# A change to a kernel

A Trainium2 kernel in Tile. Each change is traced through the code before it is run; then its result is given, and at the end why.

## The inputs

From the reference program:

~~~python
D_MODEL = 1024
BATCH = 1
SEQ = 1024
DEPTH = 1
MEM_LEN = 256
BRANCH_WIDTH = 512
N_BRANCHES = 5
GDN_HEADS = 4
GDN_HEAD_DIM = 128
GDN_CONV = 4
GDN_CHUNK = 64
CONF_WIDTH = 31
SWA_Q_HEADS = 8
SWA_KV_HEADS = 2
SWA_HEAD_DIM = 64
WINDOW = 128
REL_BUCKETS = 32
REL_MAX_DIST = 128
LRU_BLOCKS = 8
LRU_BLOCK_W = BRANCH_WIDTH // LRU_BLOCKS
LRU_CONV = 4
LRU_C = 8.0
XATTN_HEADS = 4
XATTN_HEAD_DIM = BRANCH_WIDTH // XATTN_HEADS
NORM_EPS = 1e-6
SPLIT_SIZES = (3 * BRANCH_WIDTH, BRANCH_WIDTH, GDN_HEADS, GDN_HEADS,
               2 * BRANCH_WIDTH, BRANCH_WIDTH,
               SWA_Q_HEADS * SWA_HEAD_DIM, 2 * SWA_KV_HEADS * SWA_HEAD_DIM, BRANCH_WIDTH,
               BRANCH_WIDTH, BRANCH_WIDTH,
               XATTN_HEADS * XATTN_HEAD_DIM, BRANCH_WIDTH,
               N_BRANCHES * D_MODEL)
IN_COLS = sum(SPLIT_SIZES)
_first_inputs = first_inputs
DEPTH_2 = 2
HEAD_DIM = 128
EPS = 1e-6
ROPE_THETA = 500000.0
ROT_DIM = HEAD_DIM // 4
N_MEM = 256
def setup_inputs(seed=0):
    out = dict(first_inputs(seed))
    for name, value in second_inputs(seed + 1).items():
        if name != "x":
            out[name + "_2"] = value
    return out
def setup_inputs(seed=0):
    import zlib
    import numpy as np
    out = dict(_drawn_inputs(seed))
    spreads = {}
    factors = {}
    for name, (base, spread) in spreads.items():
        noise = np.random.default_rng([zlib.crc32(name.encode()), seed]).standard_normal(out[name].shape)
        drawn = base * np.exp(spread * noise) if base else spread * noise
        out[name] = __import__('jax').numpy.asarray(drawn.astype(out[name].dtype))
    for name, factor in factors.items():
        out[name] = (out[name] * factor).astype(out[name].dtype)
    return out
~~~

## The kernel

This version passes the check below. Parts that the changes do not touch are left out, as marked.

~~~python
import math
from contextlib import ExitStack, contextmanager
from itertools import islice
import numpy as np
import concourse.bass as bass
import concourse.tile as tile
from concourse import mybir
from concourse._compat import with_exitstack
F32 = mybir.dt.float32
R32 = mybir.dt.float32r
I32 = mybir.dt.int32
AF = mybir.ActivationFunctionType
OP = mybir.AluOpType
# ... lines 14 to 23 left out
def _cols_block1():
# ... lines 25 to 44 left out
    put("gates", range(6920, 12040))
    return np.array(seq), o
_COLS, CH = _cols_block1()
# ... lines 48 to 102 left out
    same = (i[:, None] // 64) == (i[None, :] // 64)
# ... lines 104 to 132 left out
def layout(i):
    i = {k: np.asarray(v) for k, v in i.items()}
    w_in = i["w_in"][0]
    br = i["w_br"][0].copy()
    br[2] = br[2][_PAIR]
    a = {
        "x": i["x"][0], "mem": i["mem"][0], "mem2": i["mem_2"][0],
        "w_in": _chunks(w_in[:, _COLS]),
        "w_ab": np.ascontiguousarray(w_in[:, 2048:2056].reshape(8, 128, 8).transpose(1, 0, 2)),
# ... lines 142 to 149 left out
        "odd_w_in": _chunks(np.delete(i["odd_w_in_2"][0], np.s_[1024:2048], 1)),
        "odd_w_v": _row_parts(i["odd_w_in_2"][0][:, 1024:2048]),
        "odd_w_out": i["odd_w_out_2"][0],
        "w_pool": np.ascontiguousarray(i["even_w_pool_2"][0].transpose(1, 0, 2)),
        "ws": np.ascontiguousarray(i["odd_w_s_2"][0].transpose(2, 0, 1)),
# ... lines 155 to 161 left out
def weave(*gens, rates=()):
    live = [[0.0, i, g, rates[i] if i < len(rates) else 1.0] for i, g in enumerate(gens)]
    while live:
        e = min(live)
        try:
            c = next(e[2])
        except StopIteration:
            live.remove(e)
            continue
        e[0] += c / e[3]
        yield c / len(live)
def chain(*gens):
    for g in gens:
        yield from g
def run(gen):
    for _ in gen:
        pass
NRES = CO["onehot"][0]
class Kernel:
    def __init__(self, ctx, tc, I, O):
        self.ctx, self.tc, self.nc, self.I, self.O = ctx, tc, tc.nc, I, O
# ... lines 183 to 185 left out
        self.wp = pool("wp", 2)
        self.up = pool("up", 40)
        self.sp = pool("sp", 2)
        self.pj = pool("pj", 3, space=PSUM)
        self.ps = pool("ps", 5, space=PSUM)
        self.dp = pool("dp", 1, space=DRAM)
        self.ux = None
# ... lines 193 to 202 left out
        nc, I = self.nc, self.I
# ... lines 204 to 211 left out
    def B(self, ch):
        return self.prm[:, ch:ch + 1]
    def HB(self, ch):
        return self.hprm[:, ch:ch + 1]
    def u(self, name="u", dt=F32):
        return self.up.tile([128, 512], dt, name=name, tag="u")
    def x(self, name="x", dt=F32):
        return self.ux.tile([128, 512], dt, name=name, tag="x") if self.ux else self.u(name, dt)
    @contextmanager
    def phase(self, wide=1056, **pools):
        with ExitStack() as ctx:
            self.ux = None
            for n, b in pools.items():
                p = ctx.enter_context(self.tc.tile_pool(name=n, bufs=1 if n == "y" else b, reuse_waits="tile"))
                if n == "y":
                    self.y = p.tile([128, b, 1024], F32, name="ybig")
                else:
                    setattr(self, n, p)
            self.wide = wide
            yield
    def big(self, name="w4", n=1024, dt=F32):
        t = self.w4.tile([128, self.wide], dt, name=name, tag="w4")
        return t[:, :n]
    def pjt(self):
        return self.pj.tile([128, 512], F32, name="pj", tag="pj")
    def pst(self):
        return self.ps.tile([128, 512], F32, name="ps", tag="ps")
    def dram(self, name, shape):
        return self.dp.tile(list(shape), F32, name=name, tag=name)
    def small(self, name, n, bufs=2):
        return self.sp.tile([128, n], F32, name=name, tag=name, bufs=bufs)
    def rsqrt(self, out, v, n):
        V = self.nc.vector
# ... lines 245 to 247 left out
        V.tensor_scalar(y.bitcast(I32), v.bitcast(I32), 1, None, op0=OP.arith_shift_right)
# ... lines 249 to 254 left out
        V = self.nc.vector
# ... lines 256 to 262 left out
        V.tensor_scalar(yi, a.bitcast(I32), 1, None, op0=OP.arith_shift_right)
# ... lines 264 to 267 left out
    def split(self, hi, lo, src, scale=1.0, eng=None):
# ... lines 269 to 277 left out
        raw = self.wp.tile([128, 1024], F32, name="raw", tag="raw")[:, :n]
# ... lines 279 to 282 left out
            hi = self.wp.tile([128, 1024], R32, name="whi", tag="whi")[:, :n]
            lo = self.wp.tile([128, 1024], R32, name="wlo", tag="wlo")[:, :n]
        self.split(hi, lo, raw, eng=nc.gpsimd)
        return hi, lo
    def mm3(self, o, w, xs, h, kc):
# ... lines 288 to 290 left out
        for k in range(kc):
            xh, xl = xs[k][0][h], xs[k][1][h]
            sl = slice(k * 128, (k + 1) * 128)
            for p, (a, b) in enumerate(((hi, xh), (hi, xl), (lo, xh))):
# ... lines 295 to 301 left out
    def proj(self, ap, xs, use, kc=8):
        yield from self.turn()
        w = self.first.pop(ap.offset, None) if ap.tensor.name == self.I["w_in"].tensor.name else None
        w = w or self.load_w(ap, kc * 128)
        for h in range(2):
            p = self.pjt()
            yield from self.mm3(p, w, xs, h, kc)
            use(h, p)
        self.busy = False
    def proj_rows(self, w, xs, rows):
        nc = self.nc
        for c in range(w.shape[0]):
            yield from self.turn()
            ws = [self.load_w(w[c, kk], big=c % 2 == 1) for kk in range(2)]
            for t2 in range(4):
                p = self.pjt()
                for j in range(2):
                    o = p[:, j * 256:(j + 1) * 256]
                    h, sl = t2 // 2, slice((t2 % 2 * 2 + j) * 128, (t2 % 2 * 2 + j + 1) * 128)
                    for k in range(8):
                        wh, wl = (x[:, k % 4 * 256:(k % 4 + 1) * 256] for x in ws[k // 4])
                        xh, xl = xs[k][0][h][:, sl], xs[k][1][h][:, sl]
                        for n, (a, b) in enumerate(((xh, wh), (xl, wh), (xh, wl))):
# ... lines 325 to 331 stand in the diff
            self.busy = False
    def row_ss(self, ss, src, scale=1.0):
        junk = self.sp.tile([128, 1024], mybir.dt.bfloat16, name="junk", tag="junk", bufs=1)
        self.nc.scalar.activation(junk[:, :src.shape[-1]], src, AF.Square, scale=scale, accum_out=ss)
    def rstd(self, out, ss, n, dim, scale=1.0):
        v = self.small("rstd_v", 64)[:, :n]
        self.nc.vector.tensor_scalar(v, ss, scale / dim, EPS, op0=OP.mult, op1=OP.add)
        self.rsqrt(out, v, n)
    def rows_to_h(self, rows, g, xs, half):
        nc = self.nc
        for k in range(8):
            p = self.pst()
            for t in range(4):
                nc.tensor.transpose(p[:, t * 128:(t + 1) * 128], rows[t][:, k * 128:(k + 1) * 128], self.ident)
# ... lines 346 to 349 left out
    def norm_x(self, src, g, first):
        nc = self.nc
        xs = [([], []) for _ in range(8)]
        rows = [self.big("xrow") for _ in range(8)]
        ss8, r8 = self.small("ss8", 8, bufs=1), self.small("r8", 8, bufs=1)
        def fetch(*ts):
            for t in ts:
                nc.sync.dma_start(rows[t], src[t * 128:(t + 1) * 128, :])
# ... lines 358 to 365 left out
        for half in range(2):
            if half == 0:
                ps = [self.pst() for _ in range(5)] + [self.pjt() for _ in range(3)]
            for t in range(4):
                x = rows[half * 4 + t]
# ... lines 371 to 377 left out
            if half:
                self.rows_to_h(rows[4:], g, xs, half)
# ... lines 380 to 386 left out
    def mem_norm(self, src, g, xs, tile, part):
        nc = self.nc
        rows = []
        ss, pr, r = self.small("ssm", 2), self.small("ssp", 4), self.small("rm", 2)
        for t in range(2):
            row = [tile() for _ in range(2)]
# ... lines 393 to 396 left out
            rows.append(row)
        self.rstd(r, ss, 2, 1024)
        for t in range(2):
            for h in range(2):
                nc.vector.tensor_scalar(rows[t][h], rows[t][h], r[:, t:t + 1], None, op0=OP.mult)
        yield 1.0
        for k in range(0, 8, 2):
            p = self.pst()
            hi, lo = part(), part()
            for j in range(2):
                for t in range(2):
                    nc.tensor.transpose(p[:, j * 256 + t * 128:j * 256 + (t + 1) * 128],
                                        rows[t][k // 4][:, (k % 4 + j) * 128:(k % 4 + j + 1) * 128], self.ident)
                sl = slice(j * 256, (j + 1) * 256)
# ... lines 411 to 413 left out
    def mem_kv(self, xs, ws):
        nc = self.nc
        for name, w in ws.items():
            out = self.dram(name, (4, 128, 512))
            self.kv[name] = out
# ... lines 419 to 441 left out
    def mem_attn_head(self, q, kv, h, out):
        nc = self.nc
        V, A, T = nc.vector, nc.scalar, nc.tensor
        t = self.x("ma_kv")
        nc.sync.dma_start(t, kv[h])
# ... lines 447 to 453 left out
        for g in range(4):
            den, mx, rd = (self.small(f"ma_{n}", 2, bufs=3) for n in ("den", "mx", "rd"))
            p = self.pst()
            for j in range(2):
                sl = slice((g % 2 * 2 + j) * 128, (g % 2 * 2 + j + 1) * 128)
                for n, (o, a, b) in enumerate(mm(p[:, j * 256:(j + 1) * 256], [x[:, sl] for x in q[g // 2]],
# ... lines 460 to 464 left out
            for j in range(2):
                A.activation(e[:, j * 256:(j + 1) * 256], p[:, j * 256:(j + 1) * 256], AF.Exp, scale=sc,
                             bias=mx[:, j:j + 1], accum_out=den[:, j:j + 1])
# ... lines 468 to 481 left out
            for m in range(2):
                sv, sp = slice(256 + m * 128, 256 + (m + 1) * 128), slice(m * 256, (m + 1) * 256)
                for n, (o, a, b) in enumerate(mm(po[:, (g % 2) * 256:(g % 2 + 1) * 256], (kvh[:, sv], kvl[:, sv]),
                                                 [x[:, sp] for x in pT])):
                    T.matmul(o, a, b, start=m == 0 and n == 0, stop=m == 1 and n == 2)
            if g % 2:
                sl = slice((g // 2) * 512, (g // 2 + 1) * 512)
                V.tensor_tensor(out[:, sl], out[:, sl], po, op=OP.mult)
            yield 1.5
    def gate_z(self, zap, xs, o, y, bias=None):
        nc = self.nc
        def use(h, z):
            sl = slice(h * 512, (h + 1) * 512)
            t, w = self.x("zt"), self.x("zw")
            if bias is None:
                nc.scalar.activation(t, z, AF.Tanh, scale=0.5)
                nc.vector.tensor_tensor(w, z, o[:, sl], op=OP.mult)
            else:
                nc.scalar.activation(t, z, AF.Tanh, scale=0.5, bias=self.HB(bias))
                nc.vector.scalar_tensor_tensor(w, z, self.B(bias), o[:, sl], op0=OP.add, op1=OP.mult)
            nc.vector.scalar_tensor_tensor(y[:, sl], t, 1.0, w, op0=OP.add, op1=OP.mult)
        yield from self.proj(zap, xs, use)
    def silu2(self, zap, xs, out, bias=None):
        nc = self.nc
        def use(h, z):
            sl = slice(h * 512, (h + 1) * 512)
            t = self.x("zt")
            if bias is None:
                nc.scalar.activation(t, z, AF.Tanh, scale=0.5)
            else:
                nc.scalar.activation(t, z, AF.Tanh, scale=0.5, bias=self.HB(bias))
                nc.scalar.activation(out[:, sl], z, AF.Identity, bias=self.B(bias))
            nc.vector.scalar_tensor_tensor(out[:, sl], t, 1.0, z if bias is None else out[:, sl], op0=OP.add,
                                           op1=OP.mult)
        yield from self.proj(zap, xs, use)
    def evac(self, dst, ch=None, scale=1.0):
        def use(h, p):
            d = dst[:, h * 512:(h + 1) * 512]
            if ch is None:
                self.nc.scalar.activation(d, p, AF.Copy, scale=scale)
            elif scale == 1.0:
                self.nc.scalar.activation(d, p, AF.Identity, bias=self.B(ch))
            else:
                assert scale == 0.5
                self.nc.scalar.activation(d, p, AF.Identity, scale=scale, bias=self.HB(ch))
        return use
    def evac_split(self, ch=None):
        nc = self.nc
        q = [(t[:, :512], t[:, 512:]) for t in (self.big("q_hl", dt=R32) for _ in range(2))]
        def use(h, p):
            hi, lo = q[h]
            if ch is None:
                self.split(hi, lo, p)
                return
            nc.scalar.activation(hi, p, AF.Identity, bias=self.B(ch))
            nc.vector.scalar_tensor_tensor(lo, p, self.B(ch), hi.bitcast(F32), op0=OP.add, op1=OP.subtract)
        return q, use
    def branch_e(self, xs, name, ys):
        nc = self.nc
        mkv = self.kv[name]
        W_ = self.I["w_in"]
        prev = None
        for h in range(5):
            gens = []
            if h < 4:
                o = self.big("eo")
                cq, cz = CH["e_q"] + h, CH["e_z"] + h
                q, use = self.evac_split(cq)
                gens.append(chain(self.proj(W_[cq], xs, use), self.silu2(W_[cz], xs, o, cz)))
            if prev is not None:
                gens.append(self.mem_attn_head(prev[0], mkv, h - 1, prev[1]))
            yield from weave(*gens, rates=(1.0, 0.501))
# ... lines 554 to 557 left out
        V, nc = self.nc.vector, self.nc
# ... lines 559 to 561 left out
        V.tensor_tensor(a, a, x, op=OP.min)
        nc.scalar.activation(e, a, AF.Exp)
        V.tensor_scalar(z, e, 2.0, None, op0=OP.add)
        V.reciprocal(z, z)
        V.tensor_tensor(z, z, e, op=OP.mult)
        V.tensor_tensor(q, z, z, op=OP.mult)
# ... lines 568 to 570 left out
        V.scalar_tensor_tensor(a, a, 2.0, z, op0=OP.add, op1=OP.mult)
        V.scalar_tensor_tensor(out, x, 0.0, a, op0=OP.max, op1=OP.add)
    def conv(self, out, src, taps, w, bias=None):
        V = self.nc.vector
        if bias is None:
            V.tensor_scalar(out, src[:, :1024], w[:, 0:1], None, op0=OP.mult)
        else:
            V.tensor_scalar(out, src[:, :1024], w[:, 0:1], bias, op0=OP.mult, op1=OP.add)
# ... lines 579 to 581 left out
    def branch_d(self, xs, ys):
        nc = self.nc
        V, A = nc.vector, nc.scalar
        W_ = self.I["w_in"]
# ... lines 586 to 594 left out
        def rec(c, cb, y):
            w = self.x("d_w")
            nc.gpsimd.memset(w[:, :256], 0.0)
            for n, name in enumerate(("d_w_a", "d_w_x")):
# ... lines 599 to 604 left out
            for h in range(2):
                sl = slice(h * 512, (h + 1) * 512)
# ... lines 607 to 610 left out
                A.activation(t, pr, AF.Tanh, scale=0.5, bias=hb[:, c:c + 1])
                A.activation(b, pi, AF.Tanh, scale=0.5, bias=hb[:, 4 + c:5 + c])
                A.activation(a, t, AF.Exp, scale=hc[:, c:c + 1], bias=hc[:, c:c + 1])
                A.activation(th, t, AF.Tanh, scale=hc[:, 4 + c:5 + c], bias=hc[:, 4 + c:5 + c])
# ... lines 615 to 638 left out
    def branch_b_conv(self, xs, rows):
        nc = self.nc
        A, T = nc.scalar, nc.tensor
        V = nc.vector
        W_ = self.I["w_in"]
# ... lines 644 to 657 left out
        for c in range(5):
            gens = []
            if c < 4:
# ... lines 661 to 663 left out
                def use(h, p, buf=buf, cb_=cb_):
                    t = self.x("b_t")
                    A.activation(t, p, AF.Tanh, scale=0.5, bias=self.HB(cb_))
                    sl = slice(30 + h * 512, 30 + (h + 1) * 512)
                    V.scalar_tensor_tensor(buf[:, sl], t, 1.0, buf[:, sl], op0=OP.add, op1=OP.mult)
# ... lines 669 to 674 left out
    def branch_b(self, xs):
        nc = self.nc
        V, A = nc.vector, nc.scalar
# ... lines 678 to 686 left out
        for half in range(2):
            rows = []
            for j in range(4):
                t = half * 4 + j
                if j % 2 == 0:
                    pair = self.big("b_row")
# ... lines 693 to 723 left out
    def branch_c(self, xs, ys):
        nc = self.nc
        V, A, T = nc.vector, nc.scalar, nc.tensor
        W_ = self.I["w_in"]
# ... lines 728 to 758 left out
        def attn(j, q, o):
# ... lines 760 to 762 left out
            for bp in range(4):
# ... lines 764 to 784 left out
                for hh in range(2):
                    hd = j + 4 * hh
                    A.activation(es[:, 2 * hh:2 * hh + 2], nm[:, 2 * hh:2 * hh + 2], AF.Exp,
                                 bias=self.P("c_sinks", hd))
# ... lines 789 to 838 left out
    def gsm(self, name, n, bufs=2):
        return self.gp.tile([128, n], F32, name=name, tag=name, bufs=bufs)
    def a_gates(self, xs):
        nc = self.nc
        V, A, T = nc.vector, nc.scalar, nc.tensor
        raw = self.big("a_wab")
# ... lines 845 to 849 left out
        for h in range(2):
            p = self.pjt()
            yield from self.mm3(p, (hi, lo), xs, h, 8)
            A.activation(ab[:8, h * 512:(h + 1) * 512], p[:8], AF.Identity, bias=self.P("b_ab")[:8])
# ... lines 854 to 861 left out
        A.activation(bv, ba[:, 0:4], AF.Tanh, scale=0.5)
        V.tensor_scalar(beta, beta, 0.5, 0.5, op0=OP.mult, op1=OP.add)
# ... lines 864 to 877 left out
        for n, c in enumerate(("ubd", "blk", "e0", "e1")):
# ... lines 879 to 890 left out
        dbt = self.dram("a_bt", (32, 128))
# ... lines 892 to 896 left out
    def a_qkv(self, xs):
        nc = self.nc
        V, A, T = nc.vector, nc.scalar, nc.tensor
        self.a_fm = self.dram("a_fm", (4, 2, 128, 1024))
        self.a_rows = self.dram("a_rows", (4, 128, 2, 1024))
        ss = self.gsm("a_ss", 64, bufs=1)
        def post(h, w, cb):
# ... lines 904 to 906 left out
            for hf in range(2):
                sl = slice(hf * 512, (hf + 1) * 512)
                t = self.u("a_t")
                A.activation(t, y[:, sl], AF.Tanh, scale=0.5)
# ... lines 911 to 928 left out
        for n in range(13):
# ... lines 930 to 932 left out
            if n < 12:
                h, w = divmod(n, 3)
                ch = CH["a_qkv"] + w * 4 + h
                cb = self.big("a_cb", 1027)
                nc.gpsimd.memset(cb[:, :3], 0.0)
                gens.append(self.proj(self.I["w_in"][ch], xs, self.evac(cb[:, 3:], ch)))
            if prev is not None:
                gens.append(post(*prev))
            yield from weave(*gens, rates=(1.0, 1.201))
            prev = (h, w, cb)
        r = self.gsm("a_rq", 64, bufs=1)
        V.tensor_scalar(ss, ss, EPS, None, op0=OP.add)
# ... lines 945 to 956 left out
        self.a_sc = self.dram("a_sc", (4, 4, 1024))
# ... lines 958 to 967 left out
    def a_stage1(self):
        nc = self.nc
        V, A, T, P = nc.vector, nc.scalar, nc.tensor, nc.gpsimd
        G = self.ag["G"]
        self.a_ll = self.dram("a_ll", (4, 128, 1024))
        self.a_rec = self.dram("a_rec", (4, 128, 2, 1024))
        self.a_sys = self.dram("a_sys", (32, 4, 32, 32))
        for h in range(4):
            ll = self.big("a_ll")
            for hf in range(2):
                sl = slice(hf * 512, (hf + 1) * 512)
# ... lines 979 to 981 left out
                for n, t in enumerate((sk, sq, qd, dt)):
# ... lines 983 to 987 left out
                for j in range(4):
                    ts = slice(j * 128, (j + 1) * 128)
# ... lines 990 to 995 left out
                for x, p in ((k, pk), (q, pq)):
                    for j in range(4):
                        ts = slice(j * 128, (j + 1) * 128)
# ... lines 999 to 1005 left out
            for b in range(4):
                r = slice(b * 32, (b + 1) * 32)
# ... lines 1008 to 1010 left out
    def a_solve(self):
        nc = self.nc
        V = nc.vector
        L = self.big("a_L")
        nc.sync.dma_start(L, self.a_sys.rearrange("u b j i -> (u b) (j i)"))
        nb = self.ag["nb"]
        Lv = L.rearrange("p (j i) -> p j i", j=32)
# ... lines 1018 to 1031 left out
        self.a_T = self.dram("a_T", (2, 32, 4, 32, 32))
        for n, x in enumerate((X, XT)):
            nc.sync.dma_start(self.a_T[n].rearrange("u b i c -> (u b) (i c)"), x)
        yield 2.0
    def a_head(self, h, y):
        nc = self.nc
        V, A, T, P = nc.vector, nc.scalar, nc.tensor, nc.gpsimd
# ... lines 1039 to 1048 left out
        for t in range(8):
            c = h * 8 + t
            col = slice(c, c + 1)
            ts = slice(t * 128, (t + 1) * 128)
            kv = self.g128("a_in", 2)
            nc.sync.dma_start(kv.rearrange("p (w d) -> p w d", w=2), self.a_rows[h, :, :, ts])
# ... lines 1055 to 1068 left out
            P.tensor_scalar(kb, kv[:, :128], s["kb"][:, col], None, op0=OP.mult)
            P.tensor_scalar(kd, kv[:, :128], s["kd"][:, col], None, op0=OP.mult)
            P.tensor_scalar(vb, kv[:, 128:], s["vb"][:, col], None, op0=OP.mult)
# ... lines 1072 to 1085 left out
            for x in range(2):
                r, q = slice(x * 64, (x + 1) * 64), slice((1 - x) * 64, (2 - x) * 64)
                cs = slice(x * 128, (x + 1) * 128)
# ... lines 1089 to 1106 left out
        for hf in range(2):
# ... lines 1108 to 1111 left out
            sl = slice(hf * 512, (hf + 1) * 512)
            V.scalar_tensor_tensor(y[:, sl], p, self.P("a_norm_g"), y[:, sl], op0=OP.mult, op1=OP.mult)
        yield 1.0
    def branch_a(self, xs, ys):
# ... lines 1116 to 1118 left out
        for h in range(5):
            gens = []
            if h < 4:
                y = self.big("a_oo")
                gens.append(self.silu2(self.I["w_in"][CH["a_z"] + h], xs, y, CH["a_z"] + h))
            gens.append(self.a_head(h - 1, prev) if prev is not None else self.a_solve())
            yield from weave(*gens, rates=(1.0, 0.933))
# ... lines 1126 to 1128 left out
    def gate_plain(self, xs, ch, gt):
        def use(h, p):
            t = self.u("g_t")
            self.nc.scalar.activation(t, p, AF.Tanh, scale=0.5, bias=self.HB(CH["gates"] + ch))
            self.nc.sync.dma_start(gt[ch][:, h * 512:(h + 1) * 512], t)
        yield from self.proj(self.I["w_in"][CH["gates"] + ch], xs, use)
    def combine(self, xs, T):
        nc = self.nc
        V, A = nc.vector, nc.scalar
        for k in range(4):
            m = [self.big("t_f") for _ in range(2)]
            t = [m[0][:, :512], m[1][:, :512], m[0][:, 512:], m[1][:, 512:]]
            f11, f21 = self.pst(), self.pst()
            for f, i, j in ((f11, 0, 0), (t[2], 0, 1), (t[1], 1, 1), (f21, 1, 0)):
                hi, lo = (xs[4 * i + k][n][j].bitcast(F32) for n in range(2))
                V.tensor_tensor(f, hi, lo, op=OP.add)
            V.tensor_tensor(t[0], t[2], f11, op=OP.subtract)
            V.tensor_tensor(t[2], t[1], t[2], op=OP.subtract)
            V.tensor_tensor(t[1], t[1], t[0], op=OP.subtract)
            V.tensor_tensor(t[3], f21, t[1], op=OP.subtract)
            for n in (0, 2, 1, 3):
                hi, lo = self.x("t_hi", R32), self.x("t_lo", R32)
# ... lines 1151 to 1163 stand in the diff
        l0 = self.wp.tile([128, 1024], R32, name="wlo", tag="wlo")
# ... lines 1165 to 1172 stand in the diff
                                      (s4, raw[0][:, R], s2, OP.subtract, hb, lb, R)):
            V.tensor_tensor(o, x, y, op=op)
            self.split(h[:, sl], l[:, sl], o, eng=G)
# ... lines 1176 to 1182 stand in the diff
        def mm(o, a, b):
            hi, lo = a
            for k in range(4):
                sl = slice(k * 128, (k + 1) * 128)
# ... lines 1187 to 1202 stand in the diff
        p = mm(self.pjt(), w["3"], T[2])
# ... lines 1204 to 1226 stand in the diff
        todo = [(n, d) for n in (4, 3, 2, 1, 0) for d in range(8)]
        ts = {}
        def fetch():
            if todo:
                n, d = todo.pop(0)
                for h in range(2):
                    ts[n, d, h] = self.u("g_t")
                    nc.sync.dma_start(ts[n, d, h], gt[n * 8 + d][:, h * 512:(h + 1) * 512])
# ... lines 1235 to 1245 left out
        def branch(i, n, d, yx):
            def use(h, p):
                t = ts.pop((n, d, h))
                dst = self.y[:, d, h * 512:(h + 1) * 512]
                o = dst if i == 0 else t
                V.scalar_tensor_tensor(o, t, 1.0, p, op0=OP.add, op1=OP.mult)
                if i:
                    nc.gpsimd.tensor_tensor(dst, dst, o, op=OP.add)
            fetch()
            yield from self.proj(self.I["w_br"][n, d], yx, use, kc=4)
        order = (4, 3, 2, 1, 0)
        yx = [([], []) for _ in range(4)]
        run(results(0, order[0], yx))
        for _ in range(6):
            fetch()
        for i, n in enumerate(order):
            nxt = [([], []) for _ in range(4)]
            also = results(i + 1, order[i + 1], nxt) if i < 4 else tail
            yield from weave(chain(*(branch(i, n, d, yx) for d in range(8))), also)
            yx = nxt
    def w_rows(self, w, kc, c, ws, tile, raw):
        nc = self.nc
        for k in range(kc):
            t = raw("w_raw")
            nc.sync.dma_start(t, w[k * 128:(k + 1) * 128, c * 512:(c + 1) * 512])
            src = t
            t = tile(k)
            hi, lo = (self.u("ohi", R32), self.u("olo", R32)) if t is None else (t[:, :512], t[:, 512:])
            self.split(hi, lo, src, eng=nc.gpsimd if k % 2 else nc.vector)
            ws.append((hi, lo))
            yield 1.0
    def out_rows(self, w, kc, ws, use):
        nc = self.nc
        half = kc // 2
        nxt = []
        load = self.w_rows(w, kc, 1, nxt, lambda k: None, self.x)
        for c in range(2):
            for t in range(8):
                p = self.pjt()
                for kk in range(2):
# ... lines 1286 to 1294 left out
                    for j in range(half):
                        k = kk * half + j
                        sl = slice(j * 128, (j + 1) * 128)
                        wh, wl = ws[k]
                        for n, (x, y) in enumerate(((hi, wh), (hi, wl), (lo, wh))):
                            nc.tensor.matmul(p, x[:, sl], y, start=k == 0 and n == 0, stop=k == kc - 1 and n == 2)
                    yield 0.65 * half
                use(t, c, p)
                for _ in range(kc // 6):
                    next(load, None)
            ws = nxt
    def x1_rows(self, w, ws, gpost, src, dst, g, xs):
        nc = self.nc
        V = nc.vector
        gp = self.big("gpost")
        nc.sync.dma_start(gp, bass.AP(tensor=gpost.tensor, offset=gpost.offset, ap=[[0, 128], [1, 1024]]))
        st, late, scr = [], [], self.dram("y_c0", (8, 128, 512))
        sa = self.small("ssa", 16, bufs=1)
        def use(t, c, p):
            self.row_ss(sa[:, c * 8 + t:c * 8 + t + 1], p)
            if c == 0:
                V.tensor_scalar(sa[:, t:t + 1], sa[:, t:t + 1], 1024 * EPS, None, op0=OP.add)
                y = self.x("y_c0")
                V.tensor_copy(y, p)
                nc.sync.dma_start(scr[t], y)
                return
            x, y = self.big("x1"), self.big("y1")
            nc.sync.dma_start(x, src[t * 128:(t + 1) * 128, :])
            nc.sync.dma_start(y[:, :512], scr[t])
            nc.scalar.activation(y[:, 512:], p, AF.Copy)
            late.append((t, x, y))
            if t > 0:
                finish(*late[t - 1])
            if t == 7:
                finish(*late[7])
# ... lines 1330 to 1336 left out
        yield from self.out_rows(w, 8, ws, use)
# ... lines 1338 to 1345 left out
    def res_rows(self, w, ws, src, dst, last, half=None):
        nc = self.nc
        def use(t, c, p):
            ts = slice(t * 128, (t + 1) * 128)
            if c == 0:
                x = self.x("x2a")
                nc.sync.dma_start(x, src[ts, :512])
                nc.vector.tensor_tensor(x, x, p, op=OP.add)
                nc.sync.dma_start(dst[ts, :512], x)
                return
            x = self.big("x2")
            nc.sync.dma_start(x[:, :512], dst[ts, :512])
            nc.sync.dma_start(x[:, 512:], src[ts, 512:])
            if half:
                half(t, x)
            nc.vector.tensor_tensor(x[:, 512:], x[:, 512:], p, op=OP.add)
            last(t, x)
        yield from self.out_rows(w, 12, ws, use)
    def res_norm(self, w, ws, src, dst, g, xs):
# ... lines 1365 to 1368 left out
        yield from self.res_rows(w, ws, src, dst, last)
    def res_final(self, w, ws, src, dst, gain, out):
# ... lines 1371 to 1387 left out
        yield from self.res_rows(w, ws, src, dst, last, half)
    def rope(self):
        nc = self.nc
        V, A = nc.vector, nc.scalar
        inv = self.C("inv")[:32]
        pos = self.big("r_pos", dt=I32)[:32]
        src = self.I["pos"]
# ... lines 1395 to 1397 left out
        V.tensor_scalar(ang, kf, inv, None, op0=OP.mult)
# ... lines 1399 to 1409 left out
        A.activation(cos, ang, AF.Sin, scale=0.5)
        V.tensor_tensor(cos, cos, cos, op=OP.mult)
# ... lines 1412 to 1414 left out
    def qk_rope(self, ap, xs, dil, q):
        nc = self.nc
        V = nc.vector
        n = 512 // dil
        swap = [(a + 16) % 32 for a in range(32)]
        def use(h, p):
            sl = slice(h * 512, (h + 1) * 512)
            qv = q.rearrange("p (r n) -> p r n", r=dil)[:, :, h * n:(h + 1) * n]
            nc.scalar.activation(qv, p.rearrange("p (n r) -> p r n", r=dil), AF.Copy)
            m = self.x("r_m")
            V.tensor_tensor(m[:32], p[:32], self.cos[:, sl], op=OP.mult)
            V.stream_shuffle(m[32:64], p[:32], swap)
            s = self.x("r_s")[:32]
            nc.gpsimd.tensor_tensor(s, m[32:64], self.sin[:, sl], op=OP.mult)
            nc.gpsimd.tensor_tensor(qv[:32], m[:32].rearrange("p (n r) -> p r n", r=dil),
                                    s.rearrange("p (n r) -> p r n", r=dil), op=OP.add)
        yield from self.proj(ap, xs, use)
    def dil_unit(self, g, h, q, k, vr, st):
        nc = self.nc
        V, A, T = nc.vector, nc.scalar, nc.tensor
        sc = 128.0 ** -0.5
        dil = (1, 4, 16)[g]
        for half in range(2):
            po = self.pst()
            for pr in range(2):
                us = [half * 4 + pr * 2 + s for s in range(2)]
# ... lines 1441 to 1444 left out
                for s, j in enumerate(us):
# ... lines 1446 to 1450 left out
                for s, j in enumerate(us):
                    x0 = wid[s]
                    sl = slice(s * 256 + x0, (s + 1) * 256)
# ... lines 1454 to 1456 left out
                V.tensor_scalar(nm, st[:, us[0]:us[1] + 1, h, 0], -sc, None, op0=OP.mult)
                yield 1.0
                pt = self.pst()
                for s, j in enumerate(us):
                    x0 = wid[s]
                    sl = slice(s * 256 + x0, (s + 1) * 256)
                    A.activation(e[:, sl], e[:, sl], AF.Exp, scale=sc, bias=nm[:, s:s + 1],
# ... lines 1464 to 1470 left out
                else:
                    for s in range(2):
                        sl = slice(s * 256 + wid[s], (s + 1) * 256)
                        V.tensor_copy(pT[:, sl], pt[:, sl])
                for s, j in enumerate(us):
# ... lines 1476 to 1488 left out
    def dilated(self, xs, rows, st):
        nc = self.nc
        V, A, T = nc.vector, nc.scalar, nc.tensor
        W_ = self.I["even_w_in"]
        def produce(h, g, q, k, vr):
            dil = (1, 4, 16)[g]
            v = vr.rearrange("p (a b d) -> p a b d", b=2, d=128)
            for b in range(1 if g == 0 else 2):
# ... lines 1497 to 1503 left out
                nc.sync.dma_start(dst, bass.AP(tensor=rows.tensor, offset=rows.offset + off * 512 + h * 128,
                                               ap=ap + [[1, 128]]))
            yield from self.qk_rope(W_[g * 8 + h], xs, dil, q)
            yield from self.qk_rope(W_[g * 8 + 4 + h], xs, dil, k)
        prev = None
        for n in range(13):
# ... lines 1510 to 1516 left out
            yield from weave(*gens, rates=(1.0, 0.402))
            prev = (g, h, q, k, vr, st[g])
    def dil_merge(self, st):
        nc = self.nc
        V, A, T = nc.vector, nc.scalar, nc.tensor
        sc = 128.0 ** -0.5
        nat = [st[0]]
        for g in (1, 2):
            scr = self.dram(f"d_scr{g}", (128, 64))
# ... lines 1526 to 1558 left out
        scr = self.dram("d_cg", (3, 4, 8, 128))
# ... lines 1560 to 1562 left out
        for h in range(4):
            for hf in range(2):
                sl = slice(hf * 512, (hf + 1) * 512)
# ... lines 1566 to 1577 left out
    def pools(self, xs):
        nc = self.nc
        V, A, T = nc.vector, nc.scalar, nc.tensor
        wpl = self.rp.tile([128, 512], F32, name="p_w")
        nc.sync.dma_start(wpl.rearrange("p (g d) -> p g d", g=4), self.I["w_pool"])
        for g in range(4):
# ... lines 1584 to 1586 left out
            yield from self.proj(self.I["even_w_in"][24 + g], xs, self.evac(x[:, 32:]))
# ... lines 1588 to 1606 left out
    def mem_attn(self, w, wz, xs, kv, c0):
        prev = None
        for h in range(5):
            gens = []
            if h < 4:
                q, use = self.evac_split()
                gens.append(chain(self.proj(w[h], xs, use), self.merges(h + 1),
                                  self.silu2(wz[h], xs, self.y[:, c0 + h])))
            if prev is not None:
                gens.append(self.mem_attn_head(prev, kv, h - 1, self.y[:, c0 + h - 1]))
            yield from weave(*gens, rates=(1.0, 0.503))
            prev = q
    def zs(self, wz, xs, c0, c1):
        for c in range(c0, c1):
            yield from self.gate_z(wz[c], xs, self.y[:, c], self.y[:, c])
    def even(self, xs, kv, tail):
        W_ = self.I["even_w_in"]
        rows = self.dram("ev_v", (8, 128, 512))
        self.merged = 0
        for i, _ in enumerate(self.proj_rows(self.I["even_w_v"], xs, rows)):
            if i == 4:
                self.rope()
            yield _
        st = [self.rp.tile([128, 8, 4, 2], F32, name=f"d_st{g}") for g in range(3)]
        yield from self.dilated(xs, rows, st)
        yield from weave(self.dil_merge(st), self.pools(xs), self.mem_attn(W_[28:32], W_[40:44], xs, kv, 8),
# ... lines 1633 to 1639 stand in the diff
        ws = self.big("o_ws")
        nc.sync.dma_start(ws.rearrange("p (g t) -> p g t", g=8), self.I["ws"])
        wv = ws.rearrange("p (g t) -> p g t", g=8)
        V.tensor_tensor(wv, wv, self.C("upper")[:, None, :].to_broadcast([128, 8, 128]), op=OP.mult)
        bias = self.big("o_b")
        src = self.I["bs"]
        nc.sync.dma_start(bias, bass.AP(tensor=src.tensor, offset=src.offset, ap=[[0, 128], [1, 1024]]))
        ones = self.x("o_ones")[:, :128]
        V.memset(ones, 1.0)
        for h in range(2):
            p = self.pst()
            T.matmul(p, ones, ws[:, h * 512:(h + 1) * 512], start=True, stop=True)
            for g in range(4):
# ... lines 1653 to 1660 stand in the diff
                row = self.big("o_row")
                nc.sync.dma_start(row, rows[t])
                st = self.small("o_st", 12)
                mv, rs = self.small("o_mv", 2), self.small("o_rs", 1)
                for h in range(2):
                    V.bn_stats(st[:, h * 6:(h + 1) * 6], row[:, h * 512:(h + 1) * 512])
                V.bn_aggr(mv, st)
                self.rsqrt1(rs, mv[:, 1:2], 1.0)
                V.tensor_scalar(row, row, mv[:, 0:1], rs, op0=OP.subtract, op1=OP.mult)
                yield 4.0
                for h in range(2):
                    p = self.pst()
                    for g in range(4):
                        gg = h * 4 + g
                        T.matmul(p[:, g * 128:(g + 1) * 128], row[:, gg * 128:(gg + 1) * 128],
                                 ws[:, gg * 128:(gg + 1) * 128], start=True, stop=True)
                    for g in range(4):
                        gg = h * 4 + g
# ... lines 1679 to 1692 stand in the diff
        x1, x2, x3 = (self.dram(f"x{n}", (1024, 1024)) for n in (1, 2, 3))
        ys = [self.dram(f"ys{n}", (4, 128, 1024)) for n in range(5)]
        self.kv = {}
        new = lambda: [([], []) for _ in range(8)]
        with self.phase(w4=13, gp=2, ux=8):
            xs = self.norm_x(I["x"], "g_pre", [I["w_in"][CH["a_qkv"]], I["w_in"][CH["a_qkv"] + 4]])
            mem, half = [], []
            def part():
# ... lines 1701 to 1704 left out
            kv = chain(self.mem_norm(I["mem"], "g_mem", mem, lambda: self.x("mrow"), part),
# ... lines 1706 to 1708 left out
            others = chain(weave(kv, c, rates=(0.63, 1)), e, weave(d, g, rates=(1.0, 0.394)))
            run(weave(self.branch_a(xs, ys[0]), self.branch_b(xs), others, rates=(1.0, 0.797, 1.0)))
        gt = self.dram("gt", (40, 128, 1024))
        self.order = [n * 8 + d for n in (4, 3, 2, 1, 0) for d in range(8)]
        with self.phase(w4=6, ux=32, wide=1024):
            run(self.gates(xs, gt))
        with self.phase(y=8):
            ws, mem = [], []
            with self.phase(w4=6, ux=16, wide=1024):
                run(self.merge(gt, ys, weave(
                    self.w_rows(I["w_out"], 8, 0, ws, lambda k: None, self.u),
                    self.mem_norm(I["mem2"], "g_mem_2", mem, lambda: self.u("mrow"), lambda: self.u("mpart", R32)),
                    rates=(1.0, 0.897))))
            xs = new()
            with self.phase(w4=9, ux=10, wide=1024):
                run(weave(self.x1_rows(I["w_out"], ws, I["g_post"], I["x"], x1, "even_norm_g_2", xs),
                          self.mem_kv(mem, {"kv2": I["w_kv2"], "kv3": I["w_kv3"]}),
                          rates=(1.907, 1.0)))
        with self.phase(w4=8, y=12, rp=1):
            ws = []
            run(self.even(xs, self.kv["kv2"], self.w_rows(I["even_w_out"], 12, 0, ws,
                                                          lambda k: self.big("w_o", dt=R32) if k < 8 else None,
# ... lines 1731 to 1739 stand in the diff
@with_exitstack
def tile_hybrid_then_even_odd(ctx, tc, I, O):
    Kernel(ctx, tc, I, O).whole()
def kernel(**inputs):
    import concourse.bacc as bacc
    from concourse.bass_utils import run_bass_kernel_spmd
    arrays = layout(inputs)
    nc = bacc.Bacc("TRN2", target_bir_lowering=False, num_devices=1)
    I = {n: nc.dram_tensor(f"in_{n}_dram", a.shape, mybir.dt.from_np(a.dtype), kind="ExternalInput").ap()
# ... lines 1749 to 1754 left out
~~~

## The check

Each version is built for the chip and then run in the instruction-level simulator with its race detector on. The run must end, and the outputs must be finite and agree with the reference within bounds. A version can fail by a data race, a semaphore race, a deadlock, NaN or inf, wrong values, a read of memory that it has not written, or a refusal by the build. The simulator fills memory that was never written with NaN and refuses most reads of bytes that still belong to an earlier tile. Tile gives a tile its slot at its first write; tiles of one tag take their slots in the order in which the code first writes them, while other ready work may be reordered; a deadlock over slots is found when the kernel is built.

## Change 1, to the kernel above

~~~diff
--- before.py
+++ after.py
@@ -325,7 +325,7 @@
                             nc.tensor.matmul(o, a, b, start=k == 0 and n == 0, stop=k == 7 and n == 2)
                         if k % 4 == 3:
                             yield 1.3
-                r = self.x("v_row")
+                r = self.u("v_row")
                 nc.scalar.activation(r, p, AF.Copy)
                 nc.sync.dma_start(rows[2 * t2:2 * t2 + 2, :, c * 256:(c + 1) * 256].rearrange("t p d -> p t d"),
                                   r.rearrange("p (t d) -> p t d", t=2))
@@ -1151,13 +1151,13 @@
                 self.split(hi, lo, t[n], eng=nc.gpsimd if n in (0, 2) else V)
                 T[n].append((hi, lo))
             yield 9.0
-    def gate_weights(self, ch):
+    def pair_weights(self, aps, tight=False):
         nc = self.nc
         V, A, G = nc.vector, nc.scalar, nc.gpsimd
         raw = []
-        for j in range(2):
+        for ap in aps:
             t = self.wp.tile([128, 1024], F32, name="raw", tag="raw")
-            nc.sync.dma_start(t, self.I["w_in"][CH["gates"] + ch + j])
+            nc.sync.dma_start(t, ap)
             raw.append(t)
         L, R = slice(0, 512), slice(512, 1024)
         h0 = self.wp.tile([128, 1024], R32, name="whi", tag="whi")
@@ -1165,8 +1165,12 @@
         self.split(h0, l0, raw[0], eng=G)
         h22, l22 = self.u("whi", R32), self.u("wlo", R32)
         self.split(h22, l22, raw[1][:, R], eng=G)
+        if tight:
+            m = [self.big("s_f") for _ in range(2)]
+            s1, s2, s3, s4 = m[0][:, L], m[0][:, R], m[1][:, L], m[1][:, R]
+        else:
+            s1, s2, s3, s4 = (self.u("s_f") for _ in range(4))
         ha, la, hb, lb = (self.big("s_w", dt=R32) for _ in range(4))
-        s1, s2, s3, s4 = (self.u("s_f") for _ in range(4))
         for o, x, y, op, h, l, sl in ((s1, raw[1][:, L], raw[1][:, R], OP.add, ha, la, L),
                                       (s2, s1, raw[0][:, L], OP.subtract, ha, la, R),
                                       (s3, raw[0][:, L], raw[1][:, L], OP.subtract, hb, lb, L),
@@ -1176,7 +1180,7 @@
         return {"11": (h0[:, L], l0[:, L]), "12": (h0[:, R], l0[:, R]), "22": (h22, l22),
                 "1": (ha[:, L], la[:, L]), "2": (ha[:, R], la[:, R]),
                 "3": (hb[:, L], lb[:, L]), "4": (hb[:, R], lb[:, R])}
-    def gate_pair(self, xs, T, w, ch, gt):
+    def pair(self, xs, T, w, use):
         nc = self.nc
         V, A = nc.vector, nc.scalar
         B = lambda i, j: [(xs[4 * i + k][0][j], xs[4 * i + k][1][j]) for k in range(4)]
@@ -1187,16 +1191,13 @@
                 for p, (x, y) in enumerate(((hi, b[k][0]), (hi, b[k][1]), (lo, b[k][0]))):
                     nc.tensor.matmul(o, x[:, sl], y, start=k == 0 and p == 0, stop=k == 3 and p == 2)
             return o
-        def out(i, j, t, src):
-            A.activation(t, src, AF.Tanh, scale=0.5, bias=self.HB(CH["gates"] + ch + i))
-            nc.sync.dma_start(gt[ch + i][:, j * 512:(j + 1) * 512], t)
-        u1, u2, u3, u5 = (self.u("g_t") for _ in range(4))
+        u1, u2, u3, u5 = (self.u("s_o") for _ in range(4))
         A.activation(u1, mm(self.pjt(), w["11"], B(0, 0)), AF.Copy)
         p = mm(self.pst(), w["2"], T[1])
         V.tensor_tensor(u2, u1, p, op=OP.add)
         p = mm(self.pst(), w["12"], B(1, 0))
         V.tensor_tensor(u1, u1, p, op=OP.add)
-        out(0, 0, u1, u1)
+        use(0, 0, u1)
         p = mm(self.pst(), w["1"], T[0])
         A.activation(u5, p, AF.Copy)
         yield 10.9
@@ -1204,23 +1205,33 @@
         V.tensor_tensor(u3, u2, p, op=OP.add)
         V.tensor_tensor(u2, u2, u5, op=OP.add)
         nc.gpsimd.tensor_tensor(u5, u5, u3, op=OP.add)
-        out(1, 1, u5, u5)
+        use(1, 1, u5)
         p = mm(self.pst(), w["22"], T[3])
         V.tensor_tensor(u3, u3, p, op=OP.add)
-        out(1, 0, u3, u3)
+        use(1, 0, u3)
         p = mm(self.pjt(), w["4"], B(1, 1))
         V.tensor_tensor(u2, u2, p, op=OP.add)
-        out(0, 1, u2, u2)
+        use(0, 1, u2)
         yield 8.2
+    def pairs(self, xs, T, aps, uses, tight=False):
+        w = self.pair_weights(aps[0], tight)
+        for n, use in enumerate(uses):
+            nxt = self.pair_weights(aps[n + 1], tight) if n + 1 < len(aps) else None
+            yield from self.pair(xs, T, w, use)
+            w = nxt
     def gates(self, xs, gt):
         T = [[], [], [], []]
         plain = 4
         yield from weave(chain(*(self.gate_plain(xs, self.order[d], gt) for d in range(plain))), self.combine(xs, T))
-        w = self.gate_weights(self.order[plain])
-        for d in range(plain, 40, 2):
-            nxt = self.gate_weights(self.order[d + 2]) if d < 38 else None
-            yield from self.gate_pair(xs, T, w, self.order[d], gt)
-            w = nxt
+        chunks = self.order[plain::2]
+        def user(ch):
+            def use(i, j, t):
+                self.nc.scalar.activation(t, t, AF.Tanh, scale=0.5, bias=self.HB(CH["gates"] + ch + i))
+                self.nc.sync.dma_start(gt[ch + i][:, j * 512:(j + 1) * 512], t)
+            return use
+        W_ = self.I["w_in"]
+        yield from self.pairs(xs, T, [(W_[CH["gates"] + ch], W_[CH["gates"] + ch + 1]) for ch in chunks],
+                              [user(ch) for ch in chunks])
     def merge(self, gt, ys, tail):
         nc = self.nc
         V, A = nc.vector, nc.scalar
@@ -1633,7 +1644,29 @@
                          rates=(1.459,))
         yield from weave(self.zs(W_[32:], xs, 0, 4), islice(tail, 8))
         yield from tail
-    def odd(self, xs, kv, tail):
+    def odd_uz(self, xs, rows, uz):
+        nc = self.nc
+        V, A = nc.vector, nc.scalar
+        W_ = self.I["odd_w_in"]
+        T = [[], [], [], []]
+        yield from weave(self.proj_rows(self.I["odd_w_v"], xs, rows), self.combine(xs, T))
+        def user(c):
+            us = {}
+            def use(i, j, t):
+                if i == 0:
+                    us[j] = t
+                else:
+                    e = self.u("s_e")
+                    A.activation(e, t, AF.Tanh, scale=0.5)
+                    V.scalar_tensor_tensor(t, e, 1.0, t, op0=OP.add, op1=OP.mult)
+                    us[j, 1] = t
+                if j in us and (j, 1) in us:
+                    u, z = us[j], us[j, 1]
+                    nc.gpsimd.tensor_tensor(u, u, z, op=OP.mult)
+                    nc.sync.dma_start(uz[c][:, j * 512:(j + 1) * 512], u)
+            return use
+        yield from self.pairs(xs, T, [(W_[c], W_[12 + c]) for c in range(8)], [user(c) for c in range(8)], tight=True)
+    def odd(self, xs, kv, rows, uz, tail):
         nc = self.nc
         V, A, T = nc.vector, nc.scalar, nc.tensor
         W_ = self.I["odd_w_in"]
@@ -1653,8 +1686,6 @@
                 sl = slice(h * 512 + g * 128, h * 512 + (g + 1) * 128)
                 V.scalar_tensor_tensor(bias[:, sl], p[:, g * 128:(g + 1) * 128], self.P("odd_ln_b_2", h * 4 + g),
                                        bias[:, sl], op0=OP.mult, op1=OP.add)
-        rows = self.dram("od_v", (8, 128, 1024))
-        yield from self.proj_rows(self.I["odd_w_v"], xs, rows)
         def mix():
             for t in range(8):
                 ts = slice(t * 128, (t + 1) * 128)
@@ -1679,14 +1710,15 @@
                         V.scalar_tensor_tensor(self.y[:, gg, ts], p[:, g * 128:(g + 1) * 128], self.P("odd_ln_g_2", gg),
                                                bias[:, gg * 128:(gg + 1) * 128], op0=OP.mult, op1=OP.add)
                     yield 1.5
-        yield from weave(self.mem_attn(W_[8:12], W_[20:24], xs, kv, 8), mix(), rates=(1.0, 1.77))
-        for c in range(8):
-            def use(h, p, c=c):
-                sl = slice(h * 512, (h + 1) * 512)
-                V.tensor_tensor(self.y[:, c, sl], self.y[:, c, sl], p, op=OP.mult)
-            yield from self.proj(W_[c], xs, use)
-        yield from self.zs(W_[12:], xs, 0, 4)
-        yield from weave(self.zs(W_[12:], xs, 4, 8), islice(tail, 9))
+                if t % 4 == 3:
+                    sl = slice((t // 4) * 512, (t // 4 + 1) * 512)
+                    for c in range(8):
+                        f = self.u("o_uz")
+                        nc.sync.dma_start(f, uz[c][:, sl])
+                        (V if c % 2 else nc.gpsimd).tensor_tensor(self.y[:, c, sl], self.y[:, c, sl], f, op=OP.mult)
+                        yield 0.8
+        yield from weave(self.mem_attn(W_[8:12], W_[20:24], xs, kv, 8), chain(mix(), islice(tail, 4)),
+                         rates=(1.0, 1.77))
         yield from tail
     def whole(self):
         I = self.I
@@ -1731,9 +1763,12 @@
                                                           self.u)))
             xs = new()
             run(self.res_norm(I["even_w_out"], ws, x1, x2, "odd_norm_g_2", xs))
+        rows, uz = self.dram("od_v", (8, 128, 1024)), self.dram("od_uz", (8, 128, 1024))
+        with self.phase(w4=6, ux=32, wide=1024):
+            run(self.odd_uz(xs, rows, uz))
         with self.phase(w4=10, y=12, wide=1024):
             ws = []
-            run(self.odd(xs, self.kv["kv3"], self.w_rows(I["odd_w_out"], 12, 0, ws,
+            run(self.odd(xs, self.kv["kv3"], rows, uz, self.w_rows(I["odd_w_out"], 12, 0, ws,
                                                          lambda k: self.big("w_o", dt=R32) if k < 9 else None,
                                                          self.u)))
             run(self.res_final(I["odd_w_out"], ws, x2, x3, I["final_g"], self.O["out"]))
~~~

### Trace

1. Hunks, in order.
 - `proj_rows`: `v_row` moves from `self.x` to `self.u`, tag "u", 40 slots.
 - `gate_weights` becomes `pair_weights(aps, tight)`: the sources are given as APs. With `tight`, s1..s4 are halves of two `big` tiles (tag "w4") in place of four "u" tiles.
 - `gate_pair` becomes `pair`: its outputs go to a callback `use(i, j, t)`.
 - `pairs` is new, and `gates` is rebuilt on it.
 - `odd_uz` is new: `proj_rows` woven with `combine`, then eight pairs `(W_[c], W_[12 + c])`, products stored to `uz`.
 - `odd`: loses its `proj_rows`, the u projections and `zs`. `mix` gains loads of `uz` and multiplies into `self.y`. The tail is `islice(tail, 4)` after `mix()`.
 - `whole`: DRAM tiles `od_v` and `od_uz`, a new phase `w4=6, ux=32, wide=1024`, and new arguments.

2. `v_row`. In `even` the phase has no `ux`, so `self.ux` is None and `self.x` already meant `self.u`; nothing changes there. In `odd_uz`, `combine` takes `t_hi` and `t_lo` for 4 k times 4 n, which is 32 "x" tiles. All stay live in T for every pair, so "x" is exactly full. `v_row` now draws on "u". The xs tiles outlive the phase that fills them. Their allocation is left out; 8 k, 2 halves, hi and lo make 32 tiles, taken here as "u", leaving 8. `v_row` is written, stored and released, so it closes.

3. Gates path. `self.order[plain::2]` is positions 4, 6, ..., 38, as `range(plain, 40, 2)` was. The callback does the Tanh in place with `self.HB(CH["gates"] + ch + i)` and stores to `gt[ch + i]`, half j, as `out` did. `nxt` is built while `n + 1 < len(aps)`. Moving the `s_f` tile() calls above `s_w` matters nothing by itself, since a slot is given at first write. Equivalent.

4. Does `tight` deadlock on w4 = 6? First writes run in loop order: m0 (s1), ha, la, m1 (s3), hb, lb. Set 0 fills all six. After its splits m0 and m1 are free, while ha, la, hb and lb are read by pair 0. Set 1 is emitted before pair 0: m0 and ha take the two free slots, and la must wait.
 - Pair 0's PE work is "11", "2", "12", "1", "3", "22", "4". Its weights come from set 0. After "1", set 0's ha and la are free; set 1's la and m1 take them. After "4", hb and lb are free for set 1's hb and lb. Total 4 + 2 = 6.
 - PE must not wait on anything stuck behind set 1. PSUM per pair: pj takes 3 of 3 ("11", "3", "4"), ps takes 4 of 5. Each reused bank is one used before this pair, whose evacuations come earlier than this pair's `nxt`.
 - Even with VectorE or GpSimd in code order, `s3` of set 1 waits only for matmul "1", and the split to hb at most for "4". Neither matmul needs an evacuation of its own pair. The cycle does not form.
 - Middle trip n = 3: set 4's m0 takes a slot that set 3's m0 or m1 released; same pattern. Last trip n = 7: `nxt` is None.

5. Other slots of the weights. "raw" has 2: set 1's raws follow set 0's four subtractions; set 2's follow set 1's, which only need pair 0, already emitted. "whi" and "wlo" in `wp` have 2: sets n and n+1, and set n+2 is emitted after pair n+1 begins only once pair n is issued. Closed.

6. Is "u" enough once `s_e` exists? During pair n: h22 and l22 of sets n and n+1 are 4, and u1, u2, u3, u5 are 4, so all 8 are used. `use(1, 1, u5)` then writes `e`, a ninth. It waits for h22 or l22 of set n, last read by `mm(self.pst(), w["22"], T[3])`. That matmul is later in code but on another engine, and needs only T, h22, l22 and a ps bank from the previous pair. It runs, two slots free, and `e` enters. The second `e`, in `use(1, 0, u3)`, takes the other slot or the first one's. The end is a wait, not a cycle.

7. Values of `use`. Outputs are (0,0) u1, (1,1) u5, (1,0) u3, (0,1) u2. i = 0 is chunk c (u) and i = 1 is chunk 12 + c (z). At (1,0): `us[0]` and `us[0, 1]` exist, so u1*u3 goes to half 0. At (0,1): u2*u5 goes to half 1. Each half is stored once. z becomes (tanh(z/2) + 1) * z, which is `gate_z` without bias. Does `pair` read a tile after its `use` altered it? u1 is last read for u2 before `use(0, 0)`; u5 is read by `u2 + u5` before it is changed; u3 is read by `u5 + u3` before. No later read, so the in-place writes are safe.

8. Operands. The GpSimd products and the `e` activation take SBUF only; GpSimd never sees PSUM, which the Trainium skill's page on PSUM forbids. W_ chunks 0..7 are u, 12..19 are z, as the removed `W_[c]` and `zs(W_[12:], ...)` used them. The matmul groups and flags are unchanged.

9. `proj_rows` with `combine` on w4 = 6: odd c loads with `big=True`. The lines in `load_w` are left out; the flag suggests two hi/lo pairs, 4 tiles, and `combine`'s m adds 2, which is 6. Each m is released by instructions issued before the next yield, and c = 3 follows c = 1's matmuls. It fits.

10. Phase space: w4 is 6 times 4 KiB and ux 32 times 2 KiB, the same as the `gates` phase, beside the same permanent pools. `self.y` is not touched in `odd_uz`; the next phase makes a new one before `odd`.

11. `mix`. At t = 3, columns 0..511 of y[0..7] have been written by t = 0..3; the multiply covers exactly these. At t = 7, columns 512..1023. `uz[c]` was stored whole in `odd_uz`, under the same tile, and Tile orders the DRAM read behind the writes. `f` is one "u" tile, loaded and consumed before the next yield; its multiply needs only earlier y writes. `mem_attn` holds y[8..11] and a few "u" tiles, and 32 + those + f stays within 40 on the printed lines.

12. w4 = 10 in `odd`. During the tail's first four: q and prev hold 4, `w_o` 4, and ws, bias and row are finished, so 8. Before that: ws, bias, q 4 and rows fit too. The rest of `tail` brings `w_o` to 9 when the q tiles are done. `islice(tail, 4)` consumes four steps and `yield from tail` continues at k = 4, so 12 entries reach `ws`. The old `islice(tail, 9)` gave the same list.

13. Precision: the seven-product form now feeds u and z without a squashing function, but with hi/lo parts and fp32 sums the added error stays near fp32 rounding. The check's bound is not printed.

14. Weighing. No certain fault was found. The riskiest new access is `e = self.u("s_e")` on a full "u" tag, together with `tight` needing all six w4 slots. Both close through PE, since `mm(self.pst(), w["22"], T[3])` and `w["4"]` depend on nothing waiting for those slots. What remains is the hidden body of `load_w` and `split`. The forecast is that the version passes.

Verdict before the run: it passes the check (chance of passing: 82 in 100).

### Result

The version passed the check.

## Why change 1 passed

A near version deadlocked:

~~~text
DeadlockException: Deadlock detected!
Tile v_row_21993 (needed by I-21994, InstActivation from kernel.py::329) is waiting for a slot of tag 'x' of pool 'ux' (bufs=32); all of that tag's slots are held by t_hi_21585, t_hi_21589, t_hi_21593, t_hi_21597, t_hi_21689, t_hi_21693, t_hi_21697, t_hi_21701, t_hi_21809, t_hi_21813, t_hi_21817, t_hi_21821, t_hi_21941, t_hi_21945, t_hi_21949, t_hi_21953, t_lo_21586, t_lo_21590, t_lo_21594, t_lo_21598, t_lo_21690, t_lo_21694, t_lo_21698, t_lo_21702, t_lo_21810, t_lo_21814, t_lo_21818, t_lo_21822, t_lo_21942, t_lo_21946, t_lo_21950, t_lo_21954.
[cut]
~~~

From that version to this one:

~~~diff
--- before.py
+++ after.py
@@ -326,5 +326,5 @@
                         if k % 4 == 3:
                             yield 1.3
-                r = self.x("v_row")
+                r = self.u("v_row")
                 nc.scalar.activation(r, p, AF.Copy)
                 nc.sync.dma_start(rows[2 * t2:2 * t2 + 2, :, c * 256:(c + 1) * 256].rearrange("t p d -> p t d"),
~~~

The place that broke in the near version is the mix of `self.proj_rows(...)` with `self.combine(xs, T)`. `combine` writes `t_hi` and `t_lo` for 4 values of k and 4 of n. That is 32 tiles of tag "x", and the phase gives `ux=32`. T keeps all of them until the last pair has multiplied by them.

In the near version `r = self.x("v_row")` asked for a 33rd. Its message lists exactly 16 `t_hi` and 16 `t_lo` as holders, with `v_row_21993` waiting. The readers that would free those slots are the pairs, written after `proj_rows`. Their first evacuation, `A.activation(u1, ...)`, uses ScalarE and a "pj" bank, as the waiting `v_row` activation does. The message names the holders but not the rest of the cycle, so this closing edge is likely only.

The rule is from the code and the message: a tag filled by tiles that outlive a loop has no slot for that loop's own tiles. `self.u("v_row")` draws on tag "u", where each row tile is freed by its store. In `even` the phase has no `ux`, so `self.x` already fell back to `self.u`. The `tight` buffers also fit: the set being built gets slots for la and m1 as the current pair's matmul "1" finishes, and has its last two "w4" slots at the latest once "4" finishes.

On a chip. No chip run of this version is shown, and a pass in the simulator leaves that open.

The trace in hindsight. The forecast was right. Step 2 decided it: 4 times 4 times 2 is 32 tiles, "exactly full", with `v_row` drawn from the other tag; the near version's list of holders confirms this count. Step 5 has two slips that do not change its outcome: one of set 0's "four subtractions", the one for s1, is `OP.add`, and `pairs` emits set n+2 before pair n+1 begins, not after. Step 2's 32 xs tiles in "u" was a guess from left-out allocation, and step 6's eight spare slots rest on it. Step 9 rested on left-out lines of `load_w`, step 11 on those of `mem_attn_head`. The pass settles that slots suffice in "u" and "w4" as built, and that step 13's lost precision stays within the check's bounds on these inputs.

To carry over. When a generator that takes tiles from a tag is woven into a phase where another generator fills that tag with long-lived tiles, count those tiles against the pool's slots and find which later instructions free them.
